# A change to a kernel

A Trainium2 kernel in Tile. Each change is traced through the code before it is run; then its result is given, and at the end why.

## The inputs

From the reference program:

~~~python
D_MODEL = 1024
BATCH = 1
SEQ = 1024
DEPTH = 2
DEC_BATCH = 1
DEC_SEQ = 512
PAST_LEN = 128
N_EVEN = (DEPTH + 1) // 2
N_ODD = DEPTH // 2
BLOCK = 128
ROPE_THETA = 10000.0
EPS = 1e-6
HEAD_DIM = 64
CONV_CH = D_MODEL // 2
CONV_WIDTH = 31
SWA_HEADS = (D_MODEL // 2) // HEAD_DIM
SWA_KV_HEADS = 2
WINDOW = 128
DIFF_HEADS = (D_MODEL // 2) // (2 * HEAD_DIM)
DIFF_WIDTH = DIFF_HEADS * 2 * HEAD_DIM
SSM_INNER = D_MODEL // 2
SSM_HEAD_DIM = 64
SSM_HEADS = SSM_INNER // SSM_HEAD_DIM
SSM_GROUPS = 2
SSM_STATE = 128
SSM_CONV = 5
SSM_CHUNK = 128
SSM_CONV_DIM = SSM_INNER + 2 * SSM_GROUPS * SSM_STATE
EVEN_SPLITS = (2 * CONV_CH, CONV_CH, SWA_HEADS * HEAD_DIM, SWA_KV_HEADS * HEAD_DIM,
               SWA_KV_HEADS * HEAD_DIM, SWA_HEADS * HEAD_DIM)
ODD_SPLITS = (DIFF_WIDTH, DIFF_WIDTH, DIFF_WIDTH, DIFF_WIDTH,
              SSM_INNER, SSM_CONV_DIM, SSM_HEADS, SSM_HEADS)
IN_EVEN = sum(EVEN_SPLITS)
IN_ODD = sum(ODD_SPLITS)
F32 = jnp.float32
~~~

The reference program's inputs, by name, type and shape:

~~~text
x_prompt: float32 [1, 1024, 1024]
x_sample: float32 [1, 512, 1024]
norm_g: float32 [2, 1024]
w_in0: float32 [1, 1024, 2816]
conv_w: float32 [1, 31, 512]
conv_b: float32 [1, 512]
conv_ln_g: float32 [1, 512]
conv_ln_b: float32 [1, 512]
sink: float32 [1, 8]
w_out0: float32 [1, 1024, 1024]
w_in1: float32 [1, 1024, 3600]
lambda_q1: float32 [1, 64]
lambda_k1: float32 [1, 64]
lambda_q2: float32 [1, 64]
lambda_k2: float32 [1, 64]
diff_norm_g: float32 [1, 128]
ssm_conv_w: float32 [1, 5, 1024]
ssm_conv_b: float32 [1, 1024]
dt_bias_f: float32 [1, 8]
dt_bias_b: float32 [1, 8]
a_log_f: float32 [1, 8]
a_log_b: float32 [1, 8]
d_skip: float32 [1, 8]
ssm_norm_g: float32 [1, 512]
w_out1: float32 [1, 1024, 1024]
final_norm_g: float32 [1024]
~~~

## The kernel

This version passes the check below. Parts that the changes do not touch are left out, as marked.

~~~python
import math
from contextlib import ExitStack, nullcontext
import numpy as np
import concourse.bass as bass
import concourse.tile as tile
from concourse import mybir
from concourse._compat import with_exitstack
F32 = mybir.dt.float32
F32R = mybir.dt.float32r
AF = mybir.ActivationFunctionType
ALU = mybir.AluOpType
AX = mybir.AxisListType
PSUM = bass.MemoryType.PSUM
DRAM = bass.MemoryType.DRAM
P = 128
DM = 1024
KT = DM // P
CH = 512
EPS = 1e-6
BIG = -1e30
LAM_INIT = 0.8 - 0.6 * math.exp(-0.3 * 1)
PC_G0, PC_G1, PC_GF, PC_CB, PC_LG, PC_LB = 0, 8, 16, 24, 28, 32
PC_CW = 36
PC_SB = PC_CW + 124
PC_SW = PC_SB + 8
PC_DG = PC_SW + 40
PC_SG = PC_DG + 1
PC_DTB = PC_SG + 4
PC_AL = PC_DTB + 1
NPRM = PC_AL + 1
RW_SINK, RW_DS, RW_LAM = 0, 8, 16
NROW = 16 + 256
PHASES = {
    "A1": (dict(cs=2, a=2, xs=1, fir=3, y6=5), dict(pjx=4, msx=1)),
    "A2": (dict(raw=2, v2=1, k4=3, v4=1, ct=4, ss=1, m2=1, sq=1, pT=5, pr=10, q6=2), dict(pjx=1, s1=3, trx=1)),
    "B1a": (dict(ct=10, ss=1, sq=1, dt=3, m2=3, a=3, y6=2), dict(pjx=4, msx=1)),
    "B1z": (dict(zr=2, zw=8, vw=8), dict(pjx=5)),
    "B1b": (dict(rk=2, lk=4, cs=2, p4=4, x3=2, bc=2, xd=2, y=2, t=1, nx=4, pb=1, yc=2, zt=1), dict(sg=1, msx=2, trx=1)),
    "B2": (dict(k4=4, v2=2, v4=2, q6=2, raw=2, pr=4, m2=2, sq=1, pT=3, ss=1, ct=2), dict(s1=2, trx=1)),
    "O1": (dict(sq=4, ct=16, ss=1, fin=16), dict(pjx=5)),
}
SHARED = dict(wr=3, e2=4, bcs=1)
BANKS = dict(pj=1, tr=1, ms=1)
@with_exitstack
def trunk_kernel(ctx, tc, x_p, x_s, xt_p, xt_s, w0, w1, wz, wdt, wo0, wo1, prm_d, row_d, cos_d, sin_d, cst_d, dlt_d, y_p, y_s):
    nc = tc.nc
    V, S, G, T_ = nc.vector, nc.scalar, nc.gpsimd, nc.tensor
    dma = nc.sync.dma_start
    def pool(name, bufs, **kw):
        return ctx.enter_context(tc.tile_pool(name=name, bufs=bufs, **kw))
# ... lines 51 to 57 left out
    def nm(s):
        cnt[0] += 1
        return f"{s}_{cnt[0]}"
    ph = {}
    def phase(name):
        if "stack" in ph:
            ph["stack"].close()
        st = ExitStack()
        if name is not None:
            ph["sb"], ph["ps"] = PHASES[name]
            kw = {} if not ph.get("on") else {"reuse_waits": "tile"}
            ph["on"] = True
            ph["sbp"] = {t: st.enter_context(tc.tile_pool(name=f"s{name}_{t}", bufs=1, **kw)) for t in ph["sb"]}
            ph["psp"] = {t: st.enter_context(tc.tile_pool(name=f"p{name}_{t}", bufs=1, space=PSUM, **kw))
                         for t in ph["ps"]}
        ph["stack"] = st
    def sb(tag, shape, dt=F32):
        if tag in SHARED:
            return wp.tile(list(shape), dt, tag=tag, name=nm(tag), bufs=SHARED[tag])
        return ph["sbp"][tag].tile(list(shape), dt, tag=tag, name=nm(tag), bufs=ph["sb"][tag])
    def pm(tag, shape=(P, CH)):
        extra = ph["ps"].get(tag + "x", 0)
        if extra:
            n = ph[tag] = (ph.get(tag, -1) + 1) % (BANKS[tag] + extra)
            if n >= BANKS[tag]:
                tag += "x"
        if tag in BANKS:
            return pp.tile(list(shape), F32, tag=tag, name=nm(tag), bufs=BANKS[tag])
        return ph["psp"][tag].tile(list(shape), F32, tag=tag, name=nm(tag), bufs=ph["ps"][tag])
    def x16():
        return xp.tile([P, KT, CH], F32R, tag="x16", name=nm("x16"))
    def tiny(n, tag, bufs=3):
        return tp.tile([P, n], F32, tag=tag, name=nm(tag), bufs=bufs)
    def const(shape, name, src=None, dt=F32):
        t = cp.tile(list(shape), dt, tag=name, name=name)
        if src is not None:
            dma(out=t, in_=src)
        return t
    def dram(shape, name, dt=F32):
        return dp.tile(list(shape), dt, tag=name, name=name)
    PAIR = (P, 2, CH)
    QUAD = (P, 4, P)
    HEADS = (P, 8, 64)
    prm = const([P, NPRM], "prm")
    cst = const([P, 5, P], "cst")
    ident = cst[:, 0, :]
    m_le, m_gt, m_ge, m_lt = (cst[:, i, :] for i in (1, 2, 3, 4))
    ones = const([P, P], "ones")
    V.memset(ones, 1.0)
    mean_w = const([P, P], "mean_w")
    V.memset(mean_w, 1.0 / 512)
    mhalf = const([P, 12], "mhalf")
    V.memset(mhalf, -0.5)
    SQ = [(x_p, y_p, 0, 2), (x_s, y_s, 2, 1)]
    XT = [xt_p, xt_s]
    CHUNKS = [(0, 0), (0, 1), (1, 0)]
    def xin(g):
        s, c = CHUNKS[g]
        return SQ[s][0].rearrange("(k p) t -> p k t", p=P)[:, :, c * CH:(c + 1) * CH]
    def yout(g):
        s, c = CHUNKS[g]
        return SQ[s][1].rearrange("(k p) t -> p k t", p=P)[:, :, c * CH:(c + 1) * CH]
    def pos(g):
        c = CHUNKS[g][1]
        return slice(c * CH, (c + 1) * CH)
    def tok(g):
        return slice(g * CH, (g + 1) * CH)
    TT = 3 * CH
    NBT = TT // P
    R = NBT * 8
    x1d = dram([P, KT, TT], "x1d")
    x2d = dram([P, KT, TT], "x2d")
    catd = [dram([P, KT, TT], f"cat{i}d") for i in range(2)]
    qd = [dram([4, P, TT], f"q{i}d") for i in range(2)]
    kd = [dram([1 if i == 0 else 4, P, TT], f"k{i}d") for i in range(2)]
    vd = [dram([1 if i == 0 else 4, P, NBT, P], f"v{i}d") for i in range(2)]
    gd = [dram([P, 4, TT], f"g{i}d") for i in range(3)]
    xbd = dram([P, NBT, 768], "xbd")
    bcd = dram([P, 4, TT], "bcd")
# ... lines 137 to 140 left out
    def rstd_of(ssq, n, scale, eps=None):
        v = tiny(12, "v")
        if eps is None:
            V.tensor_scalar(out=v[:, 0:n], in0=ssq, scalar1=scale, scalar2=EPS, op0=ALU.mult, op1=ALU.add)
        else:
            V.scalar_tensor_tensor(out=v[:, 0:n], in0=ssq, scalar=scale, in1=eps, op0=ALU.mult, op1=ALU.add)
        r = tiny(12, "r")
        G.tensor_tensor(out=r[:, 0:n], in0=v[:, 0:n], in1=mhalf[:, 0:n], op=ALU.pow)
        return r
    def tok_sum(slabs, n=4, tag="ms"):
        acc = pm(tag, (P, 12))[:, 0:n]
        for t in range(n):
            for i, sl in enumerate(slabs):
                T_.matmul(acc[:, t:t + 1], sl[:, t * P:(t + 1) * P], ones[:, 0:1],
                          start=(i == 0), stop=(i == len(slabs) - 1))
        return acc
    def tok_bcast(r, n=4, copy=True):
        bc = pm("ms", (P, n * P))
        for t in range(n):
            ph["last"] = T_.matmul(bc[:, t * P:(t + 1) * P], r[:, t:t + 1].to_broadcast([P, P]), ident,
                                   start=True, stop=True)
        if not copy:
            return bc
        o = sb("bcs", (P, n * P))
        S.activation(out=o, in_=bc, func=AF.Copy)
        return o
    def split_into(x, xh, xl, eng, g=None):
        if g is None:
            S.activation(out=xh, in_=x, func=AF.Copy)
            eng.tensor_tensor(out=xl, in0=x, in1=xh.bitcast(F32), op=ALU.subtract)
        else:
            S.activation(out=xh, in_=x, func=AF.Copy, scale=g)
            V.scalar_tensor_tensor(out=xl, in0=x, scalar=g, in1=xh.bitcast(F32), op0=ALU.mult, op1=ALU.subtract)
    def scaled(x, gcol, k, bc, n=2):
        for i in range(n):
            V.scalar_tensor_tensor(out=x[:, i, :], in0=x[:, i, :], scalar=prm[:, gcol + k + i:gcol + k + i + 1],
                                   in1=bc, op0=ALU.mult, op1=ALU.mult)
    def wide(tag="y6"):
        return sb(tag, (P, 3, CH)) if tag == "y6" else sb("a", (P, 3, CH + 30))[:, :, 0:CH]
    def tok_load(g):
        sq, c = CHUNKS[g]
        if g:
            slot = xp.tile([P, 4, DM], F32, tag="x16", name=nm("x16"))
# ... lines 184 to 192 left out
    def tok_ssq(xt):
        ssq = tiny(12, "ssq")[:, 0:4]
        for t in range(4):
            S.activation(out=xt[t], in_=xt[t], func=AF.Square, accum_out=ssq[:, t:t + 1])
        return ssq
    def x_load(g, ks):
        x, n = [], 3
        for k in range(ks.start, ks.stop, n):
            m = min(n, ks.stop - k)
            t = wide("a" if g == 1 and k == 6 else "y6")[:, 0:m, :]
            dma(out=t, in_=xin(g)[:, k:k + m, :])
            x += [(t, k, m)]
        return x
    def norm_first(x, ssq, copy=True):
        bc = tok_bcast(rstd_of(ssq, 4, 1.0 / DM), 4, copy)
        gate_ins.append(ph["last"])
        xh, xl = x16(), x16()
        for t, k, n in x:
            for i in range(n):
                scaled(t[:, i:i + 1, :], PC_G0, k + i, bc, 1)
                split_into(t[:, i, :], xh[:, k + i, :], xl[:, k + i, :], G if (k + i) // 3 == 1 else V)
        return xh, xl
    gate_ins = []
    HK = KT // 2
    def load_w(src, n=P, order=(0, 1), early=False):
        r = {}
        for i in order:
            if early:
                raw = sb("xs", (P, HK, P))
                wh, wl = (sb("fir", (P, HK, P), F32R) for _ in range(2))
            else:
                raw = sb("wr", (P, HK, P))[:, :, 0:n]
                wh, wl = (wp.tile([P, HK, P], F32R, tag=tg, name=nm(tg))[:, :, 0:n] for tg in ("wh", "wl"))
            dma(out=raw, in_=src[:, HK * i:HK * i + HK, :])
            S.activation(out=wh, in_=raw, func=AF.Copy)
            G.tensor_tensor(out=wl, in0=raw, in1=wh.bitcast(F32), op=ALU.subtract)
            r[i] = (wh, wl)
        return r
    def proj(w, x, m=P, ks=tuple(range(KT)), after=None, k0=0):
        xh, xl = x
        acc = pm("pj")[0:m, 0:xh.shape[2]]
        if after is None:
            after, held = ph.get("hold"), ks[0:1]
        else:
            held = [k for k in ks if k >= k0]
        for k in ks:
            wh, wl = w[k // HK]
            kk = k % HK
            with nullcontext() if after is None or k not in held else tc.issue_after(after.ins):
                T_.matmul(acc, wh[:, kk, :], xh[:, k, :], start=(k == ks[0]), stop=False)
                T_.matmul(acc, wh[:, kk, :], xl[:, k, :], start=False, stop=False)
                T_.matmul(acc, wl[:, kk, :], xh[:, k, :], start=False, stop=(k == ks[-1]))
        return acc
    phase("A1")
    s = [tok_ssq(tok_load(0))]
    dma(out=prm, in_=prm_d)
    x = [x_load(0, range(0, 3))]
    dma(out=cst, in_=cst_d[:, 0:5, :])
    wg = load_w(w0[1], order=(0,))
    x[0] += x_load(0, range(3, 8))
    wg.update(load_w(w0[1], order=(1,)))
    wv = load_w(w0[0], order=(0,))
    wv.update(load_w(w0[0], order=(1,), early=True))
    xt = [tok_load(1)]
    x += [x_load(1, range(8))]
    xt += [tok_load(2)]
    s += [tok_ssq(xt[0])]
    xn = [norm_first(x[0], s[0], False), norm_first(x[1], s[1])]
    s += [tok_ssq(xt[1])]
    xn += [norm_first(x_load(2, range(8)), s[2])]
    w_first = wg, wv
    rows = const([P, 16], "rows", row_d[0, 0:16].partition_broadcast(P))
    cs_ = {}
    def load_cs():
        for n, src in (("cos", cos_d), ("sin", sin_d)):
            cs_[n] = sb("cs", (P, 1024))
            dma(out=cs_[n], in_=src)
    cr = const([P, 4, P], "cr", dt=F32R)
    ngt = sb("fir", (P, 3, P))
    dma(out=ngt, in_=cst_d[:, 5:8, :])
    V.tensor_copy(out=cr[:, 0, :], in_=ident)
    V.tensor_copy(out=cr[:, 1:4, :], in_=ngt)
    ident_r, neg_lo, neg_hi = cr[:, 0, :], cr[:, 1, :], cr[:, 3, :]
    cwh = const([P, 4, 32], "cwh")
    V.memset(cwh, 0.0)
    V.tensor_scalar(out=cwh[:, :, 0:31], in0=prm[:, PC_CW:PC_CW + 124].rearrange("p (j t) -> p j t", j=4), scalar1=0.5,
                    scalar2=None, op0=ALU.mult)
    cws = const([P, 4, 16], "cws")
    V.tensor_tensor(out=cws, in0=cwh[:, :, 0::2], in1=cwh[:, :, 1::2], op=ALU.add)
    cb2 = const([P, 4], "cb2")
    V.tensor_scalar(out=cb2, in0=prm[:, PC_CB:PC_CB + 4], scalar1=2.0, scalar2=None, op0=ALU.mult)
    dgs = const([P, 1], "dgs")
    V.tensor_scalar(out=dgs, in0=prm[:, PC_DG:PC_DG + 1], scalar1=1.0 - LAM_INIT, scalar2=None, op0=ALU.mult)
    nsink = const([P, 8], "nsink")
    V.tensor_scalar(out=nsink, in0=rows[:, RW_SINK:RW_SINK + 8], scalar1=-1.0, scalar2=None, op0=ALU.mult)
    acoef = const([40, 1], "acoef")
    S.activation(out=acoef, in_=prm[0:40, PC_AL:PC_AL + 1], func=AF.Exp)
    V.tensor_scalar(out=acoef, in0=acoef, scalar1=-1.0, scalar2=None, op0=ALU.mult)
    lt0 = sb("fir", (P, 2, 2, 64))
    dma(out=lt0.rearrange("p a b d -> p (a b d)"), in_=row_d[0, RW_LAM:RW_LAM + 256].partition_broadcast(P))
    lpr = sb("fir", (P, 2, 64))
    V.tensor_tensor(out=lpr, in0=lt0[:, :, 0, :], in1=lt0[:, :, 1, :], op=ALU.mult)
    ls = const([P, 2], "ls")
    V.tensor_reduce(out=ls, in_=lpr, axis=AX.X, op=ALU.add)
    S.activation(out=ls, in_=ls, func=AF.Exp)
    nlam = const([P, 1], "nlam")
    V.tensor_tensor(out=nlam, in0=ls[:, 1:2], in1=ls[:, 0:1], op=ALU.subtract)
    V.tensor_scalar(out=nlam, in0=nlam, scalar1=-LAM_INIT, scalar2=None, op0=ALU.add)
    rk, lk, cyc = [], [], {"n": -1}
    def load_rk():
        t = sb("p4", (P, 768))[0:35]
        dma(out=t, in_=dlt_d)
        for i in range(4):
            if i < 2:
                r = sb("rk", (35, 8, P), F32R)
                for h in range(2):
                    V.tensor_copy(out=r[:, 4 * h:4 * h + 4, :], in_=t[:, 0:512].rearrange("p (a b) -> p a b", a=4))
                rk.append(r)
            l = sb("lk", (35, 2, P), F32R)
            V.tensor_copy(out=l, in_=t[:, 512:768].rearrange("p (a b) -> p a b", a=2))
            lk.append(l)
    def gate(acc, dst):
        t = sb("e2", (P, CH))
        S.activation(out=t, in_=acc, func=AF.Silu)
        dma(out=dst, in_=t)
    def gate2(acc, dst):
        t = sb("e2", (P, CH))
        S.activation(out=t, in_=acc, func=AF.Tanh, scale=0.5)
        V.scalar_tensor_tensor(out=t, in0=t, scalar=1.0, in1=acc, op0=ALU.add, op1=ALU.mult)
        dma(out=dst, in_=t)
    def rope(acc, scale, g, dst):
        cs = pos(g)
        r, rs = sb("e2", (P, CH)), sb("e2", (P, CH))
        S.activation(out=r, in_=acc, func=AF.Copy, scale=scale)
        for b in range(4):
            o = b ^ 1
            dma(out=rs[32 * b:32 * b + 32, :], in_=r[32 * o:32 * o + 32, :])
        V.tensor_tensor(out=r, in0=r, in1=cs_["cos"][:, cs], op=ALU.mult)
        G.tensor_tensor(out=rs, in0=rs, in1=cs_["sin"][:, cs], op=ALU.mult)
        V.tensor_tensor(out=r, in0=r, in1=rs, op=ALU.add)
        dma(out=dst[:, tok(g)], in_=r)
    def to_tok(src, n=4):
        pt = pm("tr", (P, n, P))
        for t in range(n):
            T_.transpose(pt[:, t, :], src[:, t * P:(t + 1) * P], ident)
        return pt
    def vproj(acc, g, dst):
        vt = sb("e2", (P, CH))
        S.activation(out=vt, in_=acc, func=AF.Copy)
        pt = to_tok(vt)
        vo = sb("e2", QUAD)
        S.activation(out=vo, in_=pt, func=AF.Copy)
        dma(out=dst[:, 4 * g:4 * g + 4, :], in_=vo)
    def each(w, fn):
        for g in range(3):
            fn(proj(w, xn[g]), g)
    def padded(pad):
        a = sb("a", (P, 3, CH + 2 * pad))
        for g, o in ((0, 0), (1, pad + CH), (2, 0), (2, pad + CH)):
            V.memset(a[:, g, o:o + pad], 0.0)
        return a
    def halo(a, pad):
        V.tensor_copy(out=a[:, 0, pad + CH:2 * pad + CH], in_=a[:, 1, pad:2 * pad])
        V.tensor_copy(out=a[:, 1, 0:pad], in_=a[:, 0, CH:CH + pad])
    GO = (2, 0, 1)
    cv, cvs = [], {}
    def glu_units(j):
        st_ = {}
        def one(g):
            if g == 0:
                st_["w"] = (load_w(w0[2 * j + 1]), load_w(w0[2 * j])) if j else w_first
                st_["a"] = padded(15)
            wg, wv = st_["w"]
            th = sb("e2", (P, CH))
            S.activation(out=th, in_=proj(wg, xn[g]), func=AF.Tanh, scale=0.5)
            V.scalar_tensor_tensor(out=st_["a"][:, g, 15:15 + CH], in0=th, scalar=1.0, in1=proj(wv, xn[g], after=gate_ins[g + 1] if j == 0 and g < 2 else None, k0=(2, 4, 0)[g]),
                                   op0=ALU.add, op1=ALU.mult)
        return st_, [lambda g=g: one(g) for g in range(3)]
    def conv_units(j, st_):
        def begin():
# ... lines 373 to 384 left out
        def taps(s0, s1):
            a, xs, f = st_["a"], st_["xs"], st_["f"]
            for t in range(s0, s1):
                V.scalar_tensor_tensor(out=f[0], in0=a[:, :, 2 * t + 1:2 * t + 512:2], scalar=cwh[:, j, 2 * t:2 * t + 1],
                                       in1=f[0], op0=ALU.mult, op1=ALU.add)
                if t < 15:
                    V.scalar_tensor_tensor(out=f[1], in0=a[:, :, 2 * t:2 * t + 513:2],
                                           scalar=cwh[:, j, 2 * t + 1:2 * t + 2], in1=f[1], op0=ALU.mult, op1=ALU.add)
                V.scalar_tensor_tensor(out=f[2], in0=xs[:, :, t:t + 256], scalar=cws[:, j, t:t + 1],
                                       in1=f[2], op0=ALU.mult, op1=ALU.add)
        def end():
            f = st_["f"]
            y = sb("y6", (P, 3, CH))
            V.tensor_tensor(out=y[:, :, 1::2], in0=f[0], in1=f[1][:, :, 1:257], op=ALU.add)
            V.tensor_tensor(out=f[0], in0=f[0], in1=f[1][:, :, 0:256], op=ALU.add)
            V.tensor_tensor(out=y[:, :, 0::2], in0=f[2], in1=f[0], op=ALU.subtract)
            cv.append(y)
            if j == 1:
                cvs["s"] = wide()
            if j:
                V.tensor_tensor(out=cvs["s"], in0=cv[0] if j == 1 else cvs["s"], in1=y, op=ALU.add)
        return [begin] + [lambda i=i: taps(i, i + 3) for i in range(1, 16, 3)] + [end]
    def conv_ln():
        sm = cvs["s"]
# ... lines 409 to 424 left out
        for j in range(4):
            dma(out=catd[0][:, j, :], in_=cv[j].rearrange("p g t -> p (g t)"))
    def load_k(src, t0, T):
        kk = []
        for t in range(2):
            lr = slice(64 - 64 * t, 128 - 64 * t)
            raw = sb("raw", (P, T))
            for a in range(2):
                dma(out=raw[64 * a:64 * a + 64], in_=src[64 * t:64 * t + 64, t0:t0 + T])
            kt = sb("k4", (P, T), F32R)
            S.activation(out=kt, in_=raw, func=AF.Copy)
            G.tensor_tensor(out=kt[lr], in0=raw[lr], in1=kt[lr].bitcast(F32), op=ALU.subtract)
            kk.append(kt)
        return kk
    def load_q(n, srcs):
        raw = sb("raw", (P, 2, n))
        for t in range(2):
            for a in range(2):
                srcs(raw[64 * a:64 * a + 64, t], t)
        q = sb("q6", (P, 3, n), F32R)
        S.activation(out=q[:, 0:2], in_=raw, func=AF.Copy)
        for t in range(2):
            hr = slice(64 * t, 64 * t + 64)
            G.tensor_tensor(out=q[hr, 2], in0=raw[hr, t], in1=q[hr, t].bitcast(F32), op=ALU.subtract)
        return q
    def swa_units(s):
        _, _, g0, ncs = SQ[s]
        t0, T = g0 * CH, ncs * CH
        NB = T // P
        st_ = {}
        def start():
            st_["k"] = load_k(kd[0][0], t0, T)
            raw = sb("raw", (P, NB, 2, 64))
            dma(out=raw.rearrange("p b g d -> p b (g d)"), in_=vd[0][0, :, t0 // P:t0 // P + NB, :])
            vt = sb(f"v{NB // 2}", (P, NB, 2, P), F32R)
            S.activation(out=vt[:, :, :, 0:64], in_=raw, func=AF.Copy)
            G.tensor_tensor(out=vt[:, :, :, 64:128], in0=raw, in1=vt[:, :, :, 0:64].bitcast(F32), op=ALU.subtract)
            st_["v"] = vt
            fetch_q(0)
        def fetch_q(b):
            tq = slice(t0 + b * P, t0 + (b + 1) * P)
            q = load_q(CH, lambda d, t: dma(out=d.rearrange("p (j t) -> p j t", j=4),
                                            in_=qd[0][:, 64 * t:64 * t + 64, tq].rearrange("j p t -> p j t")))
            st_["q", b] = q.rearrange("p g (j t) -> p g j t", j=4)
        def scores(b, g):
            kk = st_["k"]
            k0, k1 = max(b - 1, 0), min(b + 2, NB)
            nk = k1 - k0
            if g == 1 and b + 1 < NB:
                fetch_q(b + 1)
            q = st_["q", b]
# ... lines 476 to 483 left out
                          start=False, stop=True)
                mx = nmx[:, j:j + 1]
                V.tensor_reduce(out=mx, in_=o, axis=AX.X, op=ALU.max, negate=True)
                V.tensor_tensor(out=mx, in0=mx, in1=nsink[:, 4 * g + j:4 * g + j + 1], op=ALU.min)
                pr = sb("pr", (P, 384))[:, 0:nk * P]
                S.activation(out=pr, in_=o, func=AF.Exp, bias=mx, accum_out=den[:, j:j + 1])
                prs.append(pr)
            es = tiny(4, "es")
            V.tensor_tensor(out=es, in0=nmx, in1=rows[:, RW_SINK + 4 * g:RW_SINK + 4 * g + 4], op=ALU.add)
            S.activation(out=es, in_=es, func=AF.Exp)
            V.tensor_tensor(out=den, in0=den, in1=es, op=ALU.add)
            V.reciprocal(out=den, in_=den)
            for j in range(4):
                G.tensor_scalar(out=prs[j], in0=prs[j], scalar1=den[:, j:j + 1], scalar2=1.0, op0=ALU.mult,
                                op1=ALU.mult)
        def values(b, g):
            vtok, prs = st_["v"], st_[b, g]
            k0, k1 = max(b - 1, 0), min(b + 2, NB)
            nk = k1 - k0
            hr = slice(64 * g, 64 * g + 64)
            if g == 0:
                st_["o"] = sb("m2", QUAD)
            ot = st_["o"]
            oacc = pm("ms", QUAD)
            for kb in range(nk):
                pt = pm("tr", QUAD)
                for j in range(4):
                    T_.transpose(pt[:, j, :], prs[j][:, kb * P:(kb + 1) * P], ident)
                ph_, pl_ = sb("pT", QUAD, F32R), sb("pT", QUAD, F32R)
                split_into(pt, ph_, pl_, V)
                T_.matmul(oacc, vtok[:, k0 + kb, g, :], ph_, start=(kb == 0), stop=False)
                T_.matmul(oacc, vtok[:, k0 + kb, g, :], pl_, start=False, stop=(kb == nk - 1))
            S.activation(out=ot[hr], in_=oacc[hr], func=AF.Copy)
            V.tensor_tensor(out=ot[hr], in0=ot[hr], in1=oacc[64 - 64 * g:128 - 64 * g], op=ALU.add)
            if g:
                dma(out=catd[0][:, 4:8, t0 + b * P:t0 + (b + 1) * P], in_=ot)
        def unit(i):
            if i < 2 * NB:
                scores(i // 2, i % 2)
            if i:
                values((i - 1) // 2, (i - 1) % 2)
            if i == 2 * NB - 1:
                values(i // 2, i % 2)
        return [start] + [lambda i=i: unit(i) for i in range(2 * NB)]
    KO = {4: tuple(range(8)), 0: (4, 5, 6, 7, 0, 1, 2, 3)}
    def cat_units(st_, cat, gts, g, gcol=None):
        def one(k, first):
            if first:
                st_["c"] = x16(), x16()
            xh, xl = st_["c"]
            t = sb("ct", (P, CH))
            dma(out=t, in_=cat[:, k, tok(g)])
            if k in gts:
                u = sb("ct", (P, CH))
                dma(out=u, in_=gts[k][:, k % 4, tok(g)])
                V.scalar_tensor_tensor(out=t, in0=t, scalar=0.5, in1=u, op0=ALU.mult, op1=ALU.mult)
            gk = None if gcol is None or k < 4 else prm[:, gcol + k - 4:gcol + k - 3]
            split_into(t, xh[:, k, :], xl[:, k, :], V if k % 3 else G, gk)
        ks = KO[0 if gcol else 4]
        return [lambda k=k: one(k, k == ks[0]) for k in ks]
    def out_units(wo, load, res, spill, g, k0, keep=False):
        st_ = {"t": []}
        def tile_(j):
            w = load_w(wo[j], P, (0, 1) if k0 else (1, 0))
            rt = sb("ct" if keep else "e2", (P, CH))
            dma(out=rt, in_=res(g, j))
            V.tensor_tensor(out=rt, in0=proj(w, st_["c"], P, KO[k0]), in1=rt, op=ALU.add)
            if keep:
                st_["t"].append(rt)
            else:
                dma(out=spill[:, j, tok(g)], in_=rt)
            if j == 0:
                st_["ss"] = sb("ss", (P, CH))
                S.activation(out=st_["ss"], in_=rt, func=AF.Square)
            else:
                sq = sb("sq", (P, CH))
                S.activation(out=sq, in_=rt, func=AF.Square)
                V.tensor_tensor(out=st_["ss"], in0=st_["ss"], in1=sq, op=ALU.add)
        return st_, load(st_), [lambda j=j: tile_(j) for j in range(KT)]
    def out_norm(st_, spill, g, gcol, last):
        bc = tok_bcast(rstd_of(tok_sum([st_["ss"]]), 4, 1.0 / DM), 4, False)
        if not last:
            xh, xl = x16(), x16()
        for k in range(KT):
            if st_["t"]:
                t = st_["t"][k]
            else:
                t = sb("ct", (P, CH))
                dma(out=t, in_=spill[:, k, tok(g)])
            V.scalar_tensor_tensor(out=t, in0=t, scalar=prm[:, gcol + k:gcol + k + 1], in1=bc, op0=ALU.mult, op1=ALU.mult)
            if last:
                dma(out=yout(g)[:, k, :], in_=t)
            else:
                split_into(t, xh[:, k, :], xl[:, k, :], V if k % 3 else G)
        if not last:
            xn[g] = (xh, xl)
    def keep_w(src, st_, j):
        if j % 2 == 0:
            st_["b"] = xp.tile([P, KT, 4, P], F32R, tag="x16", name=nm("x16"))
        st_[j] = {}
        for i in (0, 1):
            raw = sb("wr", (P, HK, P))
            dma(out=raw, in_=src[:, HK * i:HK * i + HK, :])
            a, b = (st_["b"][:, HK * i:HK * i + HK, 2 * (j % 2) + v, :] for v in range(2))
            split_into(raw, a, b, G if i else V)
            st_[j][i] = a, b
    def out_last(wo, w, x, res, g, gcol, k0):
        n = CH // 2
        xh, xl = x
        for h in range(2):
            ts = slice(h * n, h * n + n)
            fin, ss = [], None
            for j in range(KT):
                if j not in w:
                    keep_w(wo[j], w, j)
                rt = sb("fin", (P, n))
                dma(out=rt, in_=res(g, j)[:, ts])
                acc = proj(w[j], (xh[:, :, ts], xl[:, :, ts]), P, KO[k0])
                V.tensor_tensor(out=rt, in0=acc, in1=rt, op=ALU.add)
                fin.append(rt)
                sq = sb("sq", (P, n))
                S.activation(out=sq, in_=rt, func=AF.Square)
                if ss is None:
                    ss = sq
# ... lines 608 to 610 left out
            for k in range(KT):
                V.scalar_tensor_tensor(out=fin[k], in0=fin[k], scalar=prm[:, gcol + k:gcol + k + 1], in1=bc,
                                       op0=ALU.mult, op1=ALU.mult)
                dma(out=yout(g)[:, k, ts], in_=fin[k])
    def xbc(j):
# ... lines 616 to 622 left out
        V.tensor_scalar(out=acc, in0=a[:, :, 0:CH], scalar1=prm[:, wc:wc + 1],
                        scalar2=prm[:, PC_SB + j:PC_SB + j + 1], op0=ALU.mult, op1=ALU.add)
# ... lines 625 to 630 left out
        if j < 6:
            for g in range(3):
                pt = to_tok(acc[:, g, :])
                vo = sb("m2", QUAD)
                S.activation(out=vo, in_=pt, func=AF.Copy)
                dma(out=xbd[:, 4 * g:4 * g + 4, j * P:(j + 1) * P], in_=vo)
    def tok_units(n, evac):
        hi, lo = [], []
        def start():
            for i in range(4):
                raw = sb("zr", (P, 2, CH))
                dma(out=raw, in_=wz[n, :, 2 * i:2 * i + 2, :])
                h, l = (sb("zv"[n] + "w", (P, 2, CH), F32R) for _ in range(2))
                for a in range(2):
                    split_into(raw[:, a, :], h[:, a, :], l[:, a, :], V if a else G)
                    hi.append(h[:, a, :])
                    lo.append(l[:, a, :])
        def one(g, t):
            xh, xl = xn[g]
            ts = slice(t * P, (t + 1) * P)
            acc = pm("pj")
            for k in range(KT):
                T_.matmul(acc, xh[:, k, ts], hi[k], start=(k == 0), stop=False)
                T_.matmul(acc, xh[:, k, ts], lo[k], start=False, stop=False)
                T_.matmul(acc, xl[:, k, ts], hi[k], start=False, stop=(k == KT - 1))
            evac(acc, 4 * g + t)
        return [start] + [lambda g=g, t=t: one(g, t) for g in GO for t in range(4)]
    def v_evac(acc, b):
        vo = sb("e2", (P, CH))
        S.activation(out=vo, in_=acc, func=AF.Copy)
        dma(out=vd[1][:, :, b, :].rearrange("h p d -> p h d"), in_=vo.rearrange("p (h d) -> p h d", h=4))
    a_t = cp.tile([P, 2, NBT, 8], F32, tag="a_t", name="a_t")
    d_t = cp.tile([P, 2, NBT, 8], F32, tag="d_t", name="d_t")
    ed = cp.tile([P, 2, 3, NBT, 8], F32, tag="ed", name="ed")
    def dtproj():
# ... lines 666 to 670 left out
        V.scalar_tensor_tensor(out=e, in0=xb, scalar=-1.0, in1=xb, op0=ALU.mult, op1=ALU.max)
        S.activation(out=e, in_=e, func=AF.Exp, scale=-1.0)
        V.tensor_scalar(out=u, in0=e, scalar1=1.0, scalar2=None, op0=ALU.add)
        V.scalar_tensor_tensor(out=e, in0=u, scalar=-1.0, in1=e, op0=ALU.add, op1=ALU.subtract)
        S.activation(out=u, in_=u, func=AF.Ln)
        V.tensor_tensor(out=u, in0=u, in1=e, op=ALU.subtract)
        V.scalar_tensor_tensor(out=u, in0=xb, scalar=0.0, in1=u, op0=ALU.max, op1=ALU.add)
        V.tensor_scalar(out=e, in0=u, scalar1=acoef, scalar2=None, op0=ALU.mult)
        for g in range(3):
            for src, dst in ((u, d_t), (e, a_t)):
                pt = pm("ms", (P, 4, 40))
                for t in range(4):
                    T_.transpose(pt[:, t, :], src[:, g, t * P:(t + 1) * P], ident[0:40, 0:40])
                for f in range(2):
                    V.tensor_copy(out=dst[:, f, 4 * g:4 * g + 4, :], in_=pt[:, :, 32 * f:32 * f + 8])
        for f, mats in enumerate(((m_le, m_gt, ones), (m_ge, m_lt, ones))):
            pd = pm("ms", (P, 3, NBT, 8))
# ... lines 688 to 690 left out
        V.tensor_tensor(out=ed[:, :, 1], in0=ed[:, :, 1], in1=d_t, op=ALU.mult)
# ... lines 692 to 709 left out
    def bch(a):
        return a.unsqueeze(2).to_broadcast([P, 8, 64])
    def ssd_units(s):
        _, _, g0, ncs = SQ[s]
        b0, NB = g0 * 4, ncs * 4
        st_ = {"prev": None}
        def load_x(b):
            t = sb("x3", (P, 768))
            dma(out=t, in_=xbd[:, b0 + b, :])
            return t
# ... lines 720 to 734 left out
        def back(b):
            if b == NB - 1:
                st_["prev"] = None
            state(load_x(b), b, 1)
            dma(out=pvd[:, b0 + b - 1, :], in_=st_["prev"].rearrange("p h d -> p (h d)"))
        def main(b):
# ... lines 741 to 772 left out
            V.tensor_tensor(out=y, in0=y, in1=yd, op=ALU.add)
            prevs = [st_["prev"], None]
            if b < NB - 1:
                pb = sb("pb", HEADS)
                dma(out=pb, in_=pvd[:, b0 + b, :].rearrange("p (h d) -> p h d", h=8))
                prevs[1] = pb
            for f in range(2):
                if prevs[f] is None:
                    continue
                yo = pm("ms", HEADS)
                for g in range(2):
                    T_.matmul(yo[:, 4 * g:4 * g + 4, :], bc[:, 2 + g, :], prevs[f][:, 4 * g:4 * g + 4, :],
                              start=True, stop=True)
                t = sb("t", HEADS)
                V.tensor_tensor(out=t, in0=yo, in1=bch(ed[:, f, 0, b0 + b, :]), op=ALU.mult)
                V.tensor_tensor(out=y, in0=y, in1=t, op=ALU.add)
            if b < NB - 1:
                state(xb, b, 0)
            yf = y.rearrange("p h d -> p (h d)")
            z = sb("zt", (P, CH))
            dma(out=z, in_=zd[:, b0 + b, :])
            V.tensor_tensor(out=yf, in0=yf, in1=z, op=ALU.mult)
            ssq = tiny(12, "ssq")[:, 0:1]
            S.activation(out=z, in_=yf, func=AF.Square, accum_out=ssq)
            r = rstd_of(ssq, 1, 1.0 / 512)
            V.tensor_scalar(out=yf, in0=yf, scalar1=r[:, 0:1], scalar2=None, op0=ALU.mult)
            pt = to_tok(yf)
            yc = sb("yc", QUAD)
            S.activation(out=yc, in_=pt, func=AF.Copy)
            dma(out=catd[1][:, 4:8, (b0 + b) * P:(b0 + b + 1) * P], in_=yc)
        return [lambda b=b: back(b) for b in range(NB - 1, 0, -1)] + [lambda b=b: main(b) for b in range(NB)]
    def diff_kv(s, h):
        _, _, g0, ncs = SQ[s]
        t0, T = g0 * CH, ncs * CH
        NB = T // P
        vt = sb(f"v{NB // 2}", (P, NB, P))
        kk = load_k(kd[1][h], t0, T)
        dma(out=vt, in_=vd[1][h, :, t0 // P:t0 // P + NB, :])
        return kk, vt
    def diff_q(g, h):
        return load_q(CH, lambda d, t: dma(out=d, in_=qd[1][h, 64 * t:64 * t + 64, tok(g)]))
    df = {"end": []}
    def diff_end():
        for o, h, g in df["end"]:
            pt = to_tok(o.rearrange("p c d -> p (c d)"))
            S.activation(out=o.rearrange("p c d -> p (c d)"), in_=pt.rearrange("p c q -> p (c q)"), func=AF.Copy, scale=dgs)
            dma(out=catd[1][:, h, tok(g)], in_=o.rearrange("p c d -> p (c d)"))
        df["end"] = []
    def diff_fetch(s, h, c):
        if c == 0:
            df["kv", s, h] = diff_kv(s, h)
        df["q", s, h, c] = diff_q(SQ[s][2] + c, h)
    def diff_units(s, h, after):
        _, _, g0, ncs = SQ[s]
        NB = 4 * ncs
        st_ = {}
        def block(b):
            if b % 4 == 1:
                if b // 4 + 1 < ncs:
                    diff_fetch(s, h, b // 4 + 1)
                elif after is not None:
                    diff_fetch(*after, 0)
            kk, vtok = df["kv", s, h]
            q = df["q", s, h, b // 4]
            if b % 4 == 0:
                st_["o"], st_["e"], st_["s"] = sb("m2", QUAD), tiny(4, "e4"), tiny(4, "s4")
            qs = slice((b % 4) * P, (b % 4 + 1) * P)
            nmx, den = tiny(2, "nmx2"), tiny(2, "den2")
            prs, o = [], None
            for t in range(2):
                hr = slice(64 * t, 64 * t + 64)
                if ncs > 1 or t == 0:
                    o = pm("s1", PAIR)
                for kc in range(ncs):
                    ks = slice(kc * CH, (kc + 1) * CH)
                    d = o[:, kc if ncs > 1 else t, :]
                    ph["seen"] = T_.matmul(d, q[:, t, qs], kk[t][:, ks], start=True, stop=False)
                    T_.matmul(d, q[hr, 2, qs], kk[t][hr, ks], start=False, stop=True)
                if ncs > 1:
                    V.tensor_reduce(out=nmx[:, t:t + 1], in_=o, axis=AX.XY, op=ALU.max, negate=True)
                elif t:
                    V.tensor_reduce(out=nmx, in_=o, axis=AX.X, op=ALU.max, negate=True)
                if ncs > 1 or t:
                    for u in ((t,) if ncs > 1 else (0, 1)):
                        pr = sb("pr", (P, ncs, CH))
                        S.activation(out=pr, in_=o if ncs > 1 else o[:, u:u + 1, :], func=AF.Exp, bias=nmx[:, u:u + 1],
                                     accum_out=den[:, u:u + 1])
                        prs.append(pr)
            V.tensor_scalar(out=st_["e"][:, b % 4:b % 4 + 1], in0=den[:, 0:1], scalar1=den[:, 0:1], scalar2=EPS,
                            op0=ALU.mult, op1=ALU.mult)
            V.reciprocal(out=den[:, 1:2], in_=den[:, 1:2])
            V.scalar_tensor_tensor(out=den[:, 1:2], in0=den[:, 1:2], scalar=nlam, in1=den[:, 0:1], op0=ALU.mult,
                                   op1=ALU.mult)
            V.scalar_tensor_tensor(out=prs[0], in0=prs[1], scalar=den[:, 1:2], in1=prs[0], op0=ALU.mult, op1=ALU.add)
            oacc = pm("ms", (P, P))
            for kc in range(ncs):
                pt = to_tok(prs[0][:, kc, :])
                pT = sb("pT", QUAD)
                S.activation(out=pT, in_=pt, func=AF.Copy)
                for i in range(4):
                    kt = 4 * kc + i
                    T_.matmul(oacc, pT[:, i, :], vtok[:, kt, :], start=(kt == 0), stop=(kt == NB - 1))
            o, c = st_["o"], b % 4
            S.activation(out=o[:, c, :], in_=oacc, func=AF.Square, accum_out=st_["s"][:, c:c + 1])
            S.activation(out=o[:, c, :], in_=oacc, func=AF.Copy)
            if c == 3:
                r = rstd_of(st_["s"], 4, 1.0 / P, st_["e"])
                G.tensor_tensor(out=o, in0=o, in1=r[:, 0:4].unsqueeze(2).to_broadcast([P, 4, P]), op=ALU.mult)
                df["end"].append((o, h, g0 + b // 4))
        def unit(b):
            block(b)
            if b % 4 == 2:
                diff_end()
        return [lambda b=b: unit(b) for b in range(NB)]
    def merge(a, f):
        na, nf, j = len(a), len(f), 0
        for i, u in enumerate(a):
            u()
            while j < nf and (j + 1) * na <= (i + 1) * nf:
                f[j]()
                j += 1
        for u in f[j:]:
            u()
    def spread(a, groups, hold=None):
        at = [[] for _ in range(len(a) + 1)]
        for f, p0, p1 in groups:
            for i, u in enumerate(f):
                at[min(len(a), p0 + i * (p1 - p0) // len(f))].append(u)
        seen = []
        for i, u in enumerate(a):
            run(at[i])
            u()
            seen.append(ph.get("seen"))
            ph["hold"] = seen[-1 - hold] if hold is not None and len(seen) > hold else None
        run(at[-1])
        ph["hold"] = None
    def tile_units(i, w, fn, order=(2, 0, 1)):
        st_ = {}
        def one(g):
            if g == order[0]:
                st_["w"] = load_w(w[i])
            fn(proj(st_["w"], xn[g]), g)
        return [lambda g=g: one(g) for g in order]
    N3 = (0, 1, 2)
    def kqv0(i):
        if i == 0:
            return tile_units(8, w0, lambda acc, g: rope(acc, 1.0, g, kd[0][0]), N3)
        if i == 1:
            return tile_units(9, w0, lambda acc, g: vproj(acc, g, vd[0][0]), N3)
        return tile_units(8 + i, w0, lambda acc, g: rope(acc, 0.125, g, qd[0][i - 2]), N3)
    def ag(j):
        return tile_units(18 + j, w0, lambda acc, g: gate2(acc, gd[0][:, j, tok(g)]), N3)
    def bg(j, order=N3):
        return tile_units(14 + j, w0, lambda acc, g: gate2(acc, gd[1][:, j, tok(g)]), order)
    def run(us):
        for u in us:
            u()
    gl = [glu_units(j) for j in range(4)]
    cu = [conv_units(j, gl[j][0]) for j in range(4)]
    run(gl[0][1])
    load_cs()
    q = [kqv0(i) for i in range(6)]
    merge(gl[1][1] + q[0], cu[0])
    merge(gl[2][1] + q[1], cu[1])
    merge(gl[3][1] + q[2], cu[2])
    merge(q[3] + q[4] + q[5], cu[3])
    conv_ln()
    run(ag(0) + ag(1))
    phase("A2")
    res0 = lambda g, j: xin(g)[:, j, :]
    so = [out_units(wo0, lambda st_, g=g: cat_units(st_, catd[0], {k: gd[k // 4] for k in range(8)}, g), res0, x1d, g, 4) for g in range(3)]
    uS, uP = swa_units(1), swa_units(0)
    merge(uS + uP[:3], ag(2) + ag(3) + bg(0) + bg(1) + bg(2, (2,)) + bg(3, (2,)))
    f, c = bg(2, (0, 1)) + bg(3, (0, 1)), so[2][1]
    merge(uP[3:10], c[0:2] + f[0:1] + c[2:4] + f[1:2] + c[4:6] + f[2:3] + c[6:] + f[3:])
    run(so[0][1])
    spread(uP[10:], [(so[2][2], 2, 7)], 2)
    out_norm(so[2][0], x1d, 2, PC_G1, False)
    phase("B1a")
    run(so[0][2])
    run(so[1][1])
    out_norm(so[0][0], x1d, 0, PC_G1, False)
    run(so[1][2])
    out_norm(so[1][0], x1d, 1, PC_G1, False)
    dtproj()
    for j in range(8):
        xbc(j)
    def kq1(h):
        return (tile_units(8 + 2 * h, w1, lambda acc, g: rope(acc, 1.0, g, kd[1][h]))
                + tile_units(9 + 2 * h, w1, lambda acc, g: rope(acc, 0.125, g, qd[1][h])))
    def cg(h):
        return tile_units(16 + h, w1, lambda acc, g: gate2(acc, gd[2][:, h, tok(g)]))
    phase("B1z")
    zu, vu = tok_units(0, lambda acc, b: gate(acc, zd[:, b, :])), tok_units(1, v_evac)
    run(zu[:6] + vu[:1] + zu[6:] + vu[1:])
    phase("B1b")
    load_cs()
    load_rk()
    sS, sP = ssd_units(1), ssd_units(0)
    units = []
    for i in range(0, 16):
        units += sP[i:i + 1] + (sS[i // 2:i // 2 + 1] if i % 2 == 0 else [])
    fl = kq1(0) + kq1(1) + kq1(2) + kq1(3)
    merge(units[:14], fl[:4])
    merge(units[14:], fl[4:])
    phase("B2")
    res1 = lambda g, j: x1d[:, j, tok(g)]
    so = [out_units(wo1, lambda st_, g=g: cat_units(st_, catd[1], {k: gd[2] for k in range(4)}, g, PC_SG), res1, x2d, g, 0, g == 0) for g in range(3)]
    dS = [u for h in range(4) for u in diff_units(1, h, (1, h + 1) if h < 3 else (0, 0))]
    dP = [u for h in range(4) for u in diff_units(0, h, (0, h + 1) if h < 3 else None)]
    diff_fetch(1, 0, 0)
    spread(dS + dP, [
        (cg(0) + cg(1), 3, 16),
        (cg(2) + cg(3), 17, 32),
        (so[2][1], 32, 36),
        (so[2][2], 36, 48),
        (so[0][1][:7], 40, 44)])
    diff_end()
    run(so[0][1][7:])
    out_norm(so[2][0], x2d, 2, PC_GF, True)
    phase("O1")
    run(so[1][1])
    w = {}
    run(so[0][2][:4])
    for j in range(4):
        so[0][2][4 + j]()
        keep_w(wo1[j], w, j)
    out_norm(so[0][0], x2d, 0, PC_GF, True)
    out_last(wo1, w, so[1][0]["c"], res1, 1, PC_GF, 0)
    phase(None)
def _tiles(w, cols):
    n = len(cols) // 128
    a = np.asarray(w)[:, cols].reshape(8, 128, n, 128)
    return np.ascontiguousarray(a.transpose(2, 1, 0, 3))
def _cols(v):
    return np.asarray(v).reshape(-1, 128).T
def _rope_tables():
    inv = (np.float32(1.0) / np.power(np.float32(10000.0), np.arange(0, 64, 2, dtype=np.float32) / np.float32(64)))
    f = np.arange(1024, dtype=np.float32)[:, None] * inv.astype(np.float32)[None, :]
    c, s = np.cos(f.astype(np.float64)).T, np.sin(f.astype(np.float64)).T
    cos = np.concatenate([c, c, c, c], axis=0).astype(np.float32)
    sin = np.concatenate([-s, s, -s, s], axis=0).astype(np.float32)
    return np.ascontiguousarray(cos), np.ascontiguousarray(sin)
def _consts():
    i = np.arange(128)
    r, c = i[:, None], i[None, :]
    big = np.float32(BIG)
    m = [r == c, r <= c, r > c, r >= c, r < c]
    m = [a.astype(np.float32) for a in m]
    m.append(np.where(c < r, big, np.float32(0)))
    m.append(np.zeros_like(m[-1]))
    m.append(np.where(c > r, big, np.float32(0)))
    return np.ascontiguousarray(np.stack(m, axis=1).astype(np.float32))
def _delta():
    d = np.zeros((35, 6, 128), np.float32)
    for i in range(3):
        for h in range(4):
            d[4 * i + h, h] = 1.0
    d[32:35, 4:6] = 1.0
    return np.ascontiguousarray(d.reshape(35, 768))
def kernel(**inputs):
    import concourse.bacc as _bacc
    from concourse.bass_utils import run_bass_kernel_spmd as _run
    inp = {k: np.asarray(v) for k, v in inputs.items()}
    ar = np.arange
    w_in0, w_in1 = inp["w_in0"][0], inp["w_in1"][0]
    o_ag, o_q, o_k, o_v, o_bg = 1024, 1536, 2048, 2176, 2304
    hp = np.concatenate([np.concatenate([64 * j + ar(64), 64 * (4 + j) + ar(64)]) for j in range(4)])
    c0 = []
# ... lines 1042 to 1051 left out
    wo0 = inp["w_out0"][0][np.concatenate([ar(512), 512 + hp])]
    wo1 = inp["w_out1"][0]
    prm = np.zeros((128, NPRM), np.float32)
    prm[:, PC_G0:PC_G0 + 8] = _cols(inp["norm_g"][0])
# ... lines 1056 to 1065 left out
    prm[:, PC_DG] = inp["diff_norm_g"][0]
    prm[:, PC_SG:PC_SG + 4] = _cols(inp["ssm_norm_g"][0])
    prm[0:8, PC_DTB], prm[32:40, PC_DTB] = inp["dt_bias_f"][0], inp["dt_bias_b"][0]
    prm[0:8, PC_AL], prm[32:40, PC_AL] = inp["a_log_f"][0], inp["a_log_b"][0]
# ... lines 1070 to 1072 left out
    arrays = {
# ... lines 1074 to 1082 left out
        "in_wo0": _tiles(wo0, ar(1024)),
        "in_wo1": _tiles(wo1, ar(1024)),
        "in_prm": prm,
        "in_row": np.ascontiguousarray(row.astype(np.float32)),
# ... lines 1087 to 1092 left out
    args = [nc.dram_tensor(k, v.shape, mybir.dt.from_np(v.dtype), kind="ExternalInput").ap() for k, v in arrays.items()]
    for k, n in (("out_p", 1024), ("out_s", 512)):
        args.append(nc.dram_tensor(k, (1024, n), F32, kind="ExternalOutput").ap())
# ... lines 1096 to 1100 left out
~~~

## The check

Each version is built for the chip and then run in the instruction-level simulator with its race detector on. The run must end, and the outputs must be finite and agree with the reference within bounds. A version can fail by a data race, a semaphore race, a deadlock, NaN or inf, wrong values, a read of memory that it has not written, or a refusal by the build. The simulator fills memory that was never written with NaN and refuses most reads of bytes that still belong to an earlier tile. Tile gives a tile its slot at its first write; tiles of one tag take their slots in the order in which the code first writes them, while other ready work may be reordered; a deadlock over slots is found when the kernel is built.

## Change 1, to the kernel above

~~~diff
--- before.py
+++ after.py
@@ -283,6 +283,8 @@
     V.tensor_scalar(out=cb2, in0=prm[:, PC_CB:PC_CB + 4], scalar1=2.0, scalar2=None, op0=ALU.mult)
     dgs = const([P, 1], "dgs")
     V.tensor_scalar(out=dgs, in0=prm[:, PC_DG:PC_DG + 1], scalar1=1.0 - LAM_INIT, scalar2=None, op0=ALU.mult)
+    dgh = const([P, 1], "dgh")
+    V.tensor_scalar(out=dgh, in0=dgs, scalar1=0.5, scalar2=None, op0=ALU.mult)
     nsink = const([P, 8], "nsink")
     V.tensor_scalar(out=nsink, in0=rows[:, RW_SINK:RW_SINK + 8], scalar1=-1.0, scalar2=None, op0=ALU.mult)
     acoef = const([40, 1], "acoef")
@@ -526,7 +528,7 @@
                 values(i // 2, i % 2)
         return [start] + [lambda i=i: unit(i) for i in range(2 * NB)]
     KO = {4: tuple(range(8)), 0: (4, 5, 6, 7, 0, 1, 2, 3)}
-    def cat_units(st_, cat, gts, g, gcol=None):
+    def cat_units(st_, cat, gts, g, gcol=None, skip=()):
         def one(k, first):
             if first:
                 st_["c"] = x16(), x16()
@@ -540,12 +542,12 @@
             gk = None if gcol is None or k < 4 else prm[:, gcol + k - 4:gcol + k - 3]
             split_into(t, xh[:, k, :], xl[:, k, :], V if k % 3 else G, gk)
         ks = KO[0 if gcol else 4]
-        return [lambda k=k: one(k, k == ks[0]) for k in ks]
+        return [lambda k=k: one(k, k == ks[0]) for k in ks if k not in skip]
     def out_units(wo, load, res, spill, g, k0, keep=False):
         st_ = {"t": []}
         def tile_(j):
             w = load_w(wo[j], P, (0, 1) if k0 else (1, 0))
-            rt = sb("ct" if keep else "e2", (P, CH))
+            rt = sb("ct" if keep and j >= 3 else "e2", (P, CH))
             dma(out=rt, in_=res(g, j))
             V.tensor_tensor(out=rt, in0=proj(w, st_["c"], P, KO[k0]), in1=rt, op=ALU.add)
             if keep:
@@ -815,6 +817,14 @@
     def diff_end():
         for o, h, g in df["end"]:
             pt = to_tok(o.rearrange("p c d -> p (c d)"))
+            if h == 3 and g < 2:
+                xh, xl = so[g][0]["c"]
+                u = sb("ct", (P, CH))
+                dma(out=u, in_=gd[2][:, h, tok(g)])
+                V.scalar_tensor_tensor(out=u, in0=pt.rearrange("p c q -> p (c q)"), scalar=dgh, in1=u, op0=ALU.mult,
+                                       op1=ALU.mult)
+                split_into(u, xh[:, h, :], xl[:, h, :], V)
+                continue
             S.activation(out=o.rearrange("p c d -> p (c d)"), in_=pt.rearrange("p c q -> p (c q)"), func=AF.Copy, scale=dgs)
             dma(out=catd[1][:, h, tok(g)], in_=o.rearrange("p c d -> p (c d)"))
         df["end"] = []
@@ -977,23 +987,20 @@
     merge(units[14:], fl[4:])
     phase("B2")
     res1 = lambda g, j: x1d[:, j, tok(g)]
-    so = [out_units(wo1, lambda st_, g=g: cat_units(st_, catd[1], {k: gd[2] for k in range(4)}, g, PC_SG), res1, x2d, g, 0, g == 0) for g in range(3)]
+    so = [out_units(wo1, lambda st_, g=g: cat_units(st_, catd[1], {k: gd[2] for k in range(4)}, g, PC_SG, (3,) if g < 2 else ()), res1, x2d, g, 0, g == 0) for g in range(3)]
     dS = [u for h in range(4) for u in diff_units(1, h, (1, h + 1) if h < 3 else (0, 0))]
     dP = [u for h in range(4) for u in diff_units(0, h, (0, h + 1) if h < 3 else None)]
     diff_fetch(1, 0, 0)
     spread(dS + dP, [
         (cg(0) + cg(1), 3, 16),
         (cg(2) + cg(3), 17, 32),
-        (so[2][1], 32, 36),
-        (so[2][2], 36, 48),
-        (so[0][1][:7], 40, 44)])
+        (so[2][1], 32, 36), (so[2][2], 36, 48), (so[0][1], 40, 44), (so[1][1][:4], 43, 47), (so[0][2][:3], 47, 48)])
     diff_end()
-    run(so[0][1][7:])
     out_norm(so[2][0], x2d, 2, PC_GF, True)
     phase("O1")
-    run(so[1][1])
+    run(so[1][1][4:])
     w = {}
-    run(so[0][2][:4])
+    run(so[0][2][3:4])
     for j in range(4):
         so[0][2][4 + j]()
         keep_w(wo1[j], w, j)
~~~

### Trace

1. The hunks in order.
 - `dgh`: a new [P,1] const in `cp`, half of `dgs`.
 - `cat_units`: a new `skip`, which drops units by k.
 - `out_units`: with `keep`, `rt` for j = 0, 1, 2 moves from tag `ct` to the shared tag `e2` (4 slots).
 - `diff_end`: for h == 3 and g < 2 the head goes from PSUM `tr` straight into `so[g][0]["c"]`, using one `ct` tile and the DRAM tensor `gd[2]`; `catd[1]` row 3 is not written.
 - `so`: `skip=(3,)` for g = 0, 1.
 - `spread`: all of `so[0][1]`, `so[1][1][:4]` and `so[0][2][:3]` now run in phase B2. O1 runs `so[1][1][4:]` and `so[0][2][3:4]`, then j = 4..7. Tags touched include `x16`, `ct`, `e2`, `ss`, `sq`, `pj`.

2. `dgh`. It is written by V from `dgs` right after `dgs`, fp32 in SBUF, 4 bytes a partition. Its reader is `diff_end`, much later. This closes.

3. The arithmetic of the fused head. The old path was `o^T * dgs`, stored, reloaded, then `(t*0.5)*u`. The new path is `(pt * dgh) * u` with `dgh = 0.5*dgs`: the same product. `in0` is the only PSUM tensor and `u` is in SBUF; the Trainium skill's page on PSUM allows a VectorE instruction one PSUM tensor input. Both are [P,512]. `gk` was None for k < 4, so a plain `split_into` matches.

4. Does `so[g][0]["c"]` exist when `diff_end` reads it? `dS` has 16 units and `dP` 32, so there are 48 indices. Head 3 of s = 0 covers units 40..47. (h=3, g=0) is appended in unit 43 and emptied in unit 46 (b = 6, `b % 4 == 2`). (h=3, g=1) is appended in 47 and emptied by the `diff_end()` after `spread`. `so[0][1]` has 7 units at 40 + 4i//7: 40, 40, 41, 41, 42, 42, 43. `so[1][1][:4]` lands at 43, 44, 45, 46. Both `c` pairs exist by then. (h=3, g=2) keeps the old path, emptied in unit 18, and `so[2]` still reads `catd[1]` row 3 at 32 or later. Closed.

5. Are all k slices written before `proj`? For g = 0: units 4, 5, 6, 7, 0, 1, 2, and k = 3 in unit 46; `so[0][2][:3]` sits at index 47, before unit 47. (h=2, g=0) is appended in 35 and stored in 38, before the read at 42 or later. For g = 1: 4..7 in B2 read only the SSD rows; 0, 1, 2 run in O1; k = 3 is written in the last `diff_end`. `out_last` comes after. Complete.

6. Does `x16` have room? Pairs of `so[2]`, `so[0]`, `so[1]` make 6 tiles. The three `xn` pairs already make 6, and their last readers are the `cg` units, placed before 32. The `keep_w` blocks in O1 follow the last reader of `so[2]`'s pair. No shortage appears.

7. Do three kept `e2` tiles starve others? `so[2][2]` lands at 36, 37, 39, 40, 42, 43, 45, 46, so its eight `rt` come before the three kept at 47. Afterwards `out_norm` takes `ct`, and O1 takes `ct` and `fin`; no later printed line asks for `e2`. Tag `e2` belongs to `wp`, which outlives the phase. In O1, five kept `ct` plus cat temporaries fit in 16.

8. What of `ss`? `if j == 0: st_["ss"] = sb("ss", (P, CH))`. B2 has `ss=1`. `so[2]`'s `ss` is written from index 36 and last read by `tok_sum([st_["ss"]])` in `out_norm(so[2][0], ...)`, after `spread`. `so[0]` j = 0 asks for the same single slot at index 47, ahead of that reader in code. Its `S.activation(out=st_["ss"], ...)` must wait for a later matmul.
 Is that a cycle by itself? The `tok_sum` matmuls need `ss` of `so[2]` and a `ms` bank, which diff's `oacc` releases; neither needs `so[0]`'s `ss`. Tile 1's `sq` fills the only `sq` slot and tile 2's `sq` waits behind it, but `out_norm` uses neither. If the scheduler passes over the blocked activation, the chain clears.

9. The second half of `ss`. `so[0]`'s `ss` lives in the pool `sB2_ss`, opened in `phase("B2")`. `phase("O1")` runs `ph["stack"].close()`, which ends that pool. Yet `so[0][2][3]` in O1 executes `V.tensor_tensor(out=st_["ss"], in0=st_["ss"], in1=sq, op=ALU.add)`, as do j = 4..7, and `out_norm(so[0][0], ...)` reads it last. The passing version ran all of `so[0][2]` inside O1, so its `ss` came from O1's own pool. Now a tile is written and read after its pool is closed, and its release depends on O1 instructions.

10. Do O1's pools cover those bytes? If pools stack in dictionary order from one base, B2's `k4` 16, `v2` 4, `v4` 8, `q6` 12, `raw` 8, `pr` 16, `m2` 4, `sq` 2, `pT` 6 KiB put `ss` at 76 to 78 KiB. O1's `sq` 8, `ct` 32, `fin` 16 KiB end at 56. On that layout no O1 tile overlaps, so plain corruption is not shown. The remaining hazard is the ordering of the closed pool: the release of `sB2_ss` waits on accesses that belong to the phase after it, while that phase's pools are built on the release of the earlier ones. `reuse_waits` of "tile" narrows this to overlapping tiles, which leaves a way through.

11. Remaining places. `ct=2` in B2: each cat unit takes two and frees both; `diff_end` takes one, waiting only for unit 47. `pj` has one bank and `so[0]`'s three projections drain into `e2`. PSUM pools are unchanged. These are quiet.

12. Weighing. The data flow of the fused head is sound. The one unsound thread is `ss`: one slot asked for a second time before the code's own release of the first, and the second tile carried over the closing of its pool. Both concern slots and releases, so the likeliest first failure is a wait that never clears, found at the build. A refusal or a stale-bytes read through the closed pool is next; a pass remains possible if reordering and the free bytes above 56 KiB save it.

Verdict before the run: it deadlocks (chance of passing: 30 in 100).

### Result

The version passed the check.

## Why change 1 passed

A near version produced NaN or inf:

~~~text
NonfiniteError: cat1d_83 has 65536 nan elements, 100%
~~~

From that version to this one (the hunks that bear on the fault; 3 others are left out):

~~~diff
--- before.py
+++ after.py
@@ -816,9 +818,15 @@
         for o, h, g in df["end"]:
             pt = to_tok(o.rearrange("p c d -> p (c d)"))
+            if h == 3 and g < 2:
+                xh, xl = so[g][0]["c"]
+                u = sb("ct", (P, CH))
+                dma(out=u, in_=gd[2][:, h, tok(g)])
+                V.scalar_tensor_tensor(out=u, in0=pt.rearrange("p c q -> p (c q)"), scalar=dgh, in1=u, op0=ALU.mult,
+                                       op1=ALU.mult)
+                split_into(u, xh[:, h, :], xl[:, h, :], V)
+                continue
             S.activation(out=o.rearrange("p c d -> p (c d)"), in_=pt.rearrange("p c q -> p (c q)"), func=AF.Copy, scale=dgs)
-            df["out"] = lambda o=o, h=h, g=g: dma(out=catd[1][:, h, tok(g)], in_=o.rearrange("p c d -> p (c d)"))
+            dma(out=catd[1][:, h, tok(g)], in_=o.rearrange("p c d -> p (c d)"))
         df["end"] = []
-    def diff_out():
-        df.pop("out", lambda: None)()
     def diff_fetch(s, h, c):
         if c == 0:
@@ -884,6 +892,4 @@
         def unit(b):
             block(b)
-            if b % 4 == 0:
-                diff_out()
             if b % 4 == 2:
                 diff_end()
@@ -982,5 +988,5 @@
     phase("B2")
     res1 = lambda g, j: x1d[:, j, tok(g)]
-    so = [out_units(wo1, lambda st_, g=g: cat_units(st_, catd[1], {k: gd[2] for k in range(4)}, g, PC_SG), res1, x2d, g, 0, g == 0) for g in range(3)]
+    so = [out_units(wo1, lambda st_, g=g: cat_units(st_, catd[1], {k: gd[2] for k in range(4)}, g, PC_SG, (3,) if g < 2 else ()), res1, x2d, g, 0, g == 0) for g in range(3)]
     dS = [u for h in range(4) for u in diff_units(1, h, (1, h + 1) if h < 3 else (0, 0))]
     dP = [u for h in range(4) for u in diff_units(0, h, (0, h + 1) if h < 3 else None)]
@@ -989,13 +995,11 @@
         (cg(0) + cg(1), 3, 16),
         (cg(2) + cg(3), 17, 32),
-        (so[2][1], 32, 36), (so[2][2], 36, 48), (so[0][1][:4], 36, 38), (so[0][1][4:7], 41, 41)])
+        (so[2][1], 32, 36), (so[2][2], 36, 48), (so[0][1], 40, 44), (so[1][1][:4], 43, 47), (so[0][2][:3], 47, 48)])
     diff_end()
-    diff_out()
-    run(so[0][1][7:])
     out_norm(so[2][0], x2d, 2, PC_GF, True)
     phase("O1")
-    run(so[1][1])
+    run(so[1][1][4:])
     w = {}
-    run(so[0][2][0:4])
+    run(so[0][2][3:4])
     for j in range(4):
         so[0][2][4 + j]()
~~~

The riskiest place is head 3 of chunk 0, `(h, g) = (3, 0)`: appended in unit 43 and taken by `diff_end` in unit 46, with only unit 47 left.

In the near version `diff_end` stored nothing itself. It put one lambda in `df["out"]`, and `diff_out` issued it at the next unit with `b % 4 == 0`. After unit 46 no such unit exists. The final `diff_end()` took `(3, 1)` and overwrote `df["out"]`, so the store for `(3, 0)` was never emitted. `run(so[0][1][7:])` then loaded `catd[1][:, 3, tok(0)]`: 128 x 512 = 65536 elements, the count in the message, all unwritten. The rule comes from the code: one key holds one pending store.

The passing version has no pending slot. For `h == 3 and g < 2` the head goes to `xh[:, h, :]` and `xl[:, h, :]`, and `(3,) if g < 2 else ()` removes the load of that row. Every other head is stored at once by `dma(out=catd[1][:, h, tok(g)]`. Both `c` pairs exist by then: `so[0][1]` starts at 40 and `so[1][1][:4]` at 43. Unit 46 precedes `so[0][2][:3]` at 47.

On a chip. No chip run of this version is shown, and a pass in the simulator leaves that open.

The trace in hindsight. Step 12 went wrong, resting on steps 8 and 9. Step 8 had found that `out_norm(so[2][0], ...)` needs neither the `ss` nor the `sq` of `so[0]`, so the waiting `S.activation(out=st_["ss"], ...)` closes no cycle. Step 12 still ranked a wait that never clears first, naming no ring of waits.

Step 9's facts hold: the tile is used after `sB2_ss` is closed, and its release depends on O1 instructions. Steps 10 and 12 wrongly took that for an ordering hazard. Tile's release depends on all of a tile's accessors, so the use of `ss` in O1 only delays its release. Step 10's sums, 76 to 78 KiB against 56 KiB, recount correctly; on its assumed layout no O1 tile even waits for those bytes. The passing version does carry `ss` over the phase change, and the check accepted it.

Steps 4 and 5 closed the place that broke the near version, with correct unit numbers. Step 11's "each cat unit takes two" holds only for k < 4: the units for k = 4..7 are not in `gts` and take one `ct` tile, which does not change its conclusion.

To carry over. When stores are deferred or fused at the end of a unit schedule, follow the last two items to their consumer and count that each is emitted. Call a reused slot a deadlock only after naming every wait in the ring.
